# Transformer layer: two SwiGLU blocks around sixteen-head attention, fp32 weights split

A Trainium2 kernel in raw Bass, and a series of changes to it. Each change is traced through the code, then its result is given.

SP loads weight pieces into the slots of `raw`. ScalarE copies each half piece into one of four `whi` slots, the vector engine writes the remainder to `wlo`, and the tensor engine forms three products per half. `weights_hi`, `weights_lo` and `weights_used` count these halves, so a half's number h fixes its slot h % 4 and the value each engine waits for. Each feed-forward block runs eleven column units: unit 0 multiplies directly, and units 1 to 10 use sums of weight blocks made by `sum_t1` to `sum_t4`. Tokens and activations are turned through PSUM by `x_turn` and `act_turn`, and only semaphores order the engines against each other.

## The inputs

The reference program's inputs, by name, type and shape:

~~~text
x: float32 [1, 256, 2048]
ffn1_norm: float32 [1, 2048]
ffn1_w_in: float32 [1, 2048, 11008]
ffn1_w_out: float32 [1, 5504, 2048]
mix_norm: float32 [1, 2048]
w_in: float32 [1, 2048, 6152]
q_norm_a: float32 [1, 128]
k_norm_a: float32 [1, 128]
q_norm_b: float32 [1, 128]
k_norm_b: float32 [1, 128]
forget_bias: float32 [1, 8]
rel_bias_table: float32 [32, 8]
w_out: float32 [1, 2048, 2048]
ffn2_norm: float32 [1, 2048]
ffn2_w_in: float32 [1, 2048, 11008]
ffn2_w_out: float32 [1, 5504, 2048]
~~~

## The kernel

This version passes the check below. Parts that the changes do not touch are left out, as marked.

~~~python
import math
from contextlib import ExitStack
import numpy as np
import concourse.bass as bass
from concourse import mybir
P = 128
D_MODEL, SEQ, HEAD_DIM = 2048, 256, 128
D_FF = ((8 * D_MODEL // 3 + 127) // 128) * 128
KT = D_MODEL // P
FT = D_FF // P
TB = SEQ // P
H_A = H_B = 8
N_HEADS = H_A + H_B
D_A = H_A * HEAD_DIM
EPS = 1e-6
SCALE = HEAD_DIM ** -0.5
MASKED = -1e30
NUM_BUCKETS, MAX_DISTANCE = 32, 2048
PATTERNS = ((128, 1), (512, 4), (2048, 16))
VEC = 384
W = 512
UNITS = -(-D_FF // W)
UNIT_W = [min(W, D_FF - W * j) for j in range(UNITS)]
IN_HALVES = KT // 2
N_OUT = D_MODEL // W
PASSES = 2
GROUPS = N_HEADS // 4
N_QKV = 3 * GROUPS
RAW_SLOTS, QKV_RAW_SLOTS, SLOTS, ACT_SLOTS = 6, 3, 4, 4
ACT_PAIRS = -(-FT // 2)
T1, B11, G0, T2, B21, T3, G1, B22, T4, U0 = 0, 2, 4, 6, 8, 10, 12, 14, 16, 18
UNIT_HALVES = 22
LOAD = {"B11": 0, "B12": 1, "B22": 2, "G0": 3, "B21": 4, "G1": 5, "U0": 6, "U1": 7}
IN, OUT = [0, 0], [0, 0]
IN_LEN = 2 * IN_HALVES + UNIT_HALVES * (UNITS - 1)
OUT[0] = IN[0] + IN_LEN
QKV = OUT[0] + PASSES * FT
WO = QKV + N_QKV * IN_HALVES
IN[1] = WO + N_OUT * IN_HALVES
OUT[1] = IN[1] + IN_LEN
END = OUT[1] + PASSES * FT
IN_P, OUT_P = [0, 0], [0, 0]
OUT_P[0] = 8 * UNITS
QKV_P = OUT_P[0] + PASSES * ACT_PAIRS
WO_P = QKV_P + N_QKV * 4
IN_P[1] = WO_P + N_OUT * 4
OUT_P[1] = IN_P[1] + 8 * UNITS
END_P = OUT_P[1] + PASSES * ACT_PAIRS
def unit_half(u, j):
    return IN[u] + (2 * IN_HALVES + UNIT_HALVES * (j - 1) if j else 0)
def raw_slot(n):
    for first, slots in ((OUT_P[1], RAW_SLOTS), (IN_P[1], RAW_SLOTS), (QKV_P, QKV_RAW_SLOTS), (OUT_P[0], RAW_SLOTS), (0, RAW_SLOTS)):
        if n >= first:
            return (n - first) % slots
RAW_FULL = {}
for _n in range(END_P):
    RAW_FULL[_n] = 16 * (1 + sum(1 for _m in range(_n) if raw_slot(_m) == raw_slot(_n)))
WO_ORDER = ([(0, i) for i in range(6)] + [(1, i) for i in range(6)] + [(0, 6), (0, 7), (1, 6), (1, 7)]
            + [(n, i) for n in (2, 3) for i in range(IN_HALVES)])
WO_DONE = [13, 15, 23, 31]
def logit_slot(head):
    return IN_HALVES * (3 * (head // 4) + 2) + 5 + 2 * (head % 4)
def layer(nc, io, out):
    f32, f32r = mybir.dt.float32, mybir.dt.float32r
    ALU, ACT, AX = mybir.AluOpType, mybir.ActivationFunctionType, mybir.AxisListType
    ctx = ExitStack()
    with ctx:
        place = [-(-nc.sbuf_base // 512) * 512]
        def sb(name, shape, dtype=f32):
            size = -(-int(np.prod(shape[1:])) * 4 // 32) * 32
            t = nc.alloc_sbuf_tensor_at(name, shape, dtype, offset=place[0])
            place[0] += size
            return t
# ... lines 74 to 139 left out
        bank = [ctx.enter_context(nc.psum_tensor(f"bank{i}", [P, W], f32)) for i in range(8)]
# ... lines 141 to 143 left out
        vec_dram = nc.dram_tensor("bias_vector", (1, H_A * VEC), f32).ap()
        scratch = nc.dram_tensor("bias_vectors", (P, H_A * VEC), f32).ap()
        def unit_banks(j):
            return (bank[6], bank[7], bank[2], bank[3]) if j % 2 else (bank[0], bank[1], bank[2], bank[3])
        def x_turn_banks(s, n):
            if s == 0:
                return bank[4:6] if n % 2 == 0 else bank[6:8]
            if s == 1:
                return out_banks[n]
            return bank[4:6] if n == 3 else bank[0:2]
        def act_turn_banks(j):
            return bank[2:4] if j == UNITS - 1 else bank[4:6]
        def sem(name):
            return ctx.enter_context(nc.semaphore(name))
        raw_full = [sem(f"raw_full{s}") for s in range(RAW_SLOTS)]
        def piece_half(n, i, n_el):
            return raw[:, raw_slot(n), i * n_el:(i + 1) * n_el]
        def s_sum(f):
            k, b = ((4, 1), (0, 0), (0, 1), (4, 0))[f]
            return xg[:, k:k + 4, b * P:(b + 1) * P]
        def act_slot(u, c, p):
            return ((PASSES * u + c) * ACT_PAIRS + p) % ACT_SLOTS
# ... lines 166 to 189 left out
        block = ctx.enter_context(nc.Block())
        @block.sync
        def _(sp):
            def free(n):
                for u in range(2):
                    if IN_P[u] <= n < OUT_P[u]:
                        j, i = (n - IN_P[u]) // 8, (n - IN_P[u]) % 8
                        if j == 0:
                            return weights_lo, IN[u] + 2 * i + 2
                        if i in (LOAD["B11"], LOAD["B21"]):
                            return sums_done, 4 * ((UNITS - 1) * u + j)
                        last = {LOAD["B12"]: T3, LOAD["B22"]: B22, LOAD["G0"]: G0, LOAD["G1"]: G1, LOAD["U0"]: U0, LOAD["U1"]: U0 + 2}[i]
                        return weights_lo, unit_half(u, j) + last + 2
                    end = (QKV_P, END_P)[u]
                    if OUT_P[u] <= n < end:
                        c, q = (n - OUT_P[u]) // ACT_PAIRS, (n - OUT_P[u]) % ACT_PAIRS
                        return weights_lo, OUT[u] + FT * c + min(2 * q + 2, FT)
                return weights_lo, QKV + 2 * (n - QKV_P) + 2
            def piece(n, src, tiles, w):
                slot = raw_slot(n)
                before = [m for m in range(n) if raw_slot(m) == slot]
                if before:
                    sem_free, value = free(before[-1])
                    sp.wait_ge(sem_free, value)
                sp.dma_start(raw[:, slot, 0:tiles * w].rearrange("p (k f) -> p k f", k=tiles), src).then_inc(raw_full[slot], 16)
# ... lines 215 to 277 left out
            def x_power(s):
                pool.wait_ge(xms_ready, s + 1)
                pool.tensor_tensor(rstd[:, s, :], xms[:, s, :], neg_half[:, 0:TB], ALU.pow).then_inc(rstd_ready, 1)
# ... lines 281 to 304 left out
        def _(pe):
            mm = nc.tensor.matmul
            def half(h, banks, ks, w, stationary, k_total):
                pe.wait_ge(weights_lo, h + 1)
                slot = h % SLOTS
                for i, k in enumerate(ks):
                    hi, lo = whi[:, slot, i * w:(i + 1) * w], wlo[:, slot, i * w:(i + 1) * w]
                    for b in range(TB):
# ... lines 313 to 315 left out
                        last = mm(banks[b][:, 0:w], stationary[:, k, 1, tok], hi, start=False, stop=k == k_total - 1,
                                  skip_group_check=True)
                last.then_inc(weights_used, 1)
            def x_turn(s, n):
                if s:
                    pe.wait_ge(x_updated, 8 * (s - 1) + 2 * (n + 1))
                else:
                    pe.wait_ge(x_loaded[n], 16)
                before = 16 * s + 4 * (n if s else n - 1)
                if before > 0:
                    pe.wait_ge(x_ready, before)
                banks = x_turn_banks(s, n)
                for i in range(4):
                    for b in range(TB):
                        last = nc.tensor.transpose(banks[i // 2][:, (i % 2) * SEQ + b * P:(i % 2) * SEQ + (b + 1) * P],
                                                   x[:, b, (4 * n + i) * P:(4 * n + i + 1) * P], ident[:])
                last.then_inc(x_psum, 1)
            def act_turn(u, j):
                pe.wait_ge(act_f_done, 2 * (UNITS * u + j + 1))
                if UNITS * u + j:
                    pe.wait_ge(act_copied, ACT_PAIRS * u + 2 * j)
                banks = act_turn_banks(j)
                for i in range(UNIT_W[j] // P):
                    for b in range(TB):
                        last = nc.tensor.transpose(banks[i // 2][:, (i % 2) * SEQ + b * P:(i % 2) * SEQ + (b + 1) * P],
                                                   gset[:, j % 2, b, i * P:(i + 1) * P], ident[:])
                last.then_inc(act_psum, 1)
            def small_products():
                pe.wait_ge(gains2_loaded, 6 * 16)
                rows = 2 * KT + 4
                nc.tensor.transpose(bank[6][:, 0:rows], gain_rows2[:], ident[0:rows, 0:rows]).then_inc(gains_psum, 1)
                pe.wait_ge(vec_loaded, 48)
                mm(bank[7][0:H_A, 0:VEC], table[:], one_hot[:], start=True, stop=True).then_inc(vec_psum, 1)
            def form(h, bank_out, stationary, w, start):
                for i in range(2):
                    pe.wait_ge(weights_lo, h + i + 1)
                    slot = (h + i) % SLOTS
                    for k in range(2):
                        hi, lo = whi[:, slot, k * w:(k + 1) * w], wlo[:, slot, k * w:(k + 1) * w]
                        st_hi, st_lo = stationary(2 * i + k, 0), stationary(2 * i + k, 1)
                        mm(bank_out[:, 0:w], st_hi, hi, start=start and i == 0 and k == 0, stop=False, skip_group_check=True)
                        mm(bank_out[:, 0:w], st_hi, lo, start=False, stop=False, skip_group_check=True)
                        last = mm(bank_out[:, 0:w], st_lo, hi, start=False, stop=i == 1 and k == 1, skip_group_check=True)
                    last.then_inc(weights_used, 1)
            def plain(h, k, banks, starts, w, last_k):
                pe.wait_ge(weights_lo, h + 1)
                slot = h % SLOTS
                for i in range(2):
                    hi, lo = whi[:, slot, i * w:(i + 1) * w], wlo[:, slot, i * w:(i + 1) * w]
                    for b in range(TB):
                        tok = slice(b * P, (b + 1) * P)
                        mm(banks[b][:, 0:w], xs[:, k + i, 0, tok], hi, start=starts[b] and k + i == 0, stop=False, skip_group_check=True)
                        mm(banks[b][:, 0:w], xs[:, k + i, 0, tok], lo, start=False, stop=False, skip_group_check=True)
                        last = mm(banks[b][:, 0:w], xs[:, k + i, 1, tok], hi, start=False, stop=k + i == last_k, skip_group_check=True)
                last.then_inc(weights_used, 1)
            def plain_unit(u):
                Y, V, Z, X = unit_banks(0)
                base, w, s = IN[u], UNIT_W[0], 2 * u
                for hh in range(IN_HALVES):
                    if u == 0 and hh % 2 == 0:
                        x_turn(0, hh // 2)
                    pe.wait_ge(x_ready, 16 * s + 2 * hh + 2)
                    plain(base + hh, 2 * hh, (Z, X), (True, True), w, KT - 1)
                    if u == 0 and hh == 7:
                        small_products()
                    if u == 1 and hh == 2:
                        x_turn(2, 3)
                for hh in range(IN_HALVES):
                    plain(base + IN_HALVES + hh, 2 * hh, (V, Y), (True, True), w, KT - 1)
            def unit(u, j):
                Y, V, Z, X = unit_banks(j)
                base, w, first = unit_half(u, j), UNIT_W[j], (UNITS - 1) * u + j - 1
                blk0, blk1 = slice(0, P), slice(P, 2 * P)
                if j == 1:
                    pe.wait_ge(silu_done, 2 * (UNITS * u + 1))
                    pe.wait_ge(s_ready, 4 * (u + 1))
                    if u == 0:
                        pe.wait_ge(vec_ready, 1)
                else:
                    pe.wait_ge(gate_added, 2 * first)
                form(base + T1, Z, lambda k, t: sf[:, 0, k, t, :], w, True)
                form(base + B11, Y, lambda k, t: xs[:, 8 + k, t, blk0], w, True)
                pe.wait_ge(copied, 3 * first + 1)
                for i in range(2):
                    plain(base + G0 + i, 2 * i, (Z, X), (False, True), w, -1)
                pe.wait_ge(copied, 3 * first + 2)
                form(base + T2, Y, lambda k, t: sf[:, 1, k, t, :], w, False)
                act_turn(u, j - 1)
                form(base + B21, V, lambda k, t: xs[:, 12 + k, t, blk0], w, True)
                pe.wait_ge(copied, 3 * first + 3)
                form(base + T3, Y, lambda k, t: sf[:, 2, k, t, :], w, False)
                for i in range(2):
                    plain(base + G1 + i, 4 + 2 * i, (Z, X), (False, False), w, 7)
                form(base + B22, Z, lambda k, t: sf[:, 3, k, t, :], w, False)
                pe.wait_ge(w_done, first + 1)
                form(base + T4, Y, lambda k, t: xs[:, 12 + k, t, blk1], w, False)
                for i in range(4):
                    plain(base + U0 + i, 2 * i, (V, Y), (False, False), w, 7)
            def ffn_out(u):
                for c in range(PASSES):
                    banks = out_banks[2 * c:2 * c + 2]
                    pe.wait_ge(act_copied, ACT_PAIRS * u + (2 * UNITS if c else 2 * (UNITS - 1)))
                    for k in range(FT):
                        h = OUT[u] + FT * c + k
                        slot, a = h % SLOTS, act_slot(u, c, k // 2)
                        pe.wait_ge(aw_ready, ACT_PAIRS * (PASSES * u + c) + k // 2 + 1)
                        pe.wait_ge(weights_lo, h + 1)
                        for b in range(TB):
                            tok = slice(b * P, (b + 1) * P)
                            st_hi, st_lo = aw_hi[:, a, k % 2, tok], aw_lo[:, a, k % 2, tok]
                            for i in range(2):
# ... lines 427 to 429 left out
                                last = mm(banks[i][b][:], st_lo, hi, start=False, stop=k == FT - 1, skip_group_check=True)
                        last.then_inc(weights_used, 1)
                        if c == 0 and k == 3:
                            act_turn(u, UNITS - 1)
                        if c == 1 and u == 0 and k in (4, 8):
                            x_turn(1, k // 4 - 1)
            def qk_turn(m, r):
                pe.wait_ge(qn_ready, 2 * (m + 1))
                if m or r:
                    pe.wait_ge(qkT_ready, 2 * m + r)
                for i in range(2):
                    for b in range(TB):
                        last = nc.tensor.transpose(turn_bank[:, i * SEQ + b * P:i * SEQ + (b + 1) * P],
                                                   qn[:, b, (2 * r + i) * P:(2 * r + i + 1) * P], ident[:])
                last.then_inc(qk_psum, 1)
            def forget_product():
                pe.wait_ge(wf_ready, 1)
                for b in range(TB):
                    tok = slice(b * P, (b + 1) * P)
                    at = b * 2 * H_B
                    for k in range(KT):
# ... lines 451 to 453 left out
                        last = mm(o_bank[:, at + H_B:at + 2 * H_B], xs[:, k, 0, tok], wf_lo[:, k, :], start=False, stop=k == KT - 1,
                                  skip_group_check=True)
                last.then_inc(f_psum, 1)
            def forget_sums():
                pe.wait_ge(nlf_ready, 1)
                pe.wait_ge(mixer_loaded, 5 * 16)
                mm(o_bank[:, 0:H_B], upper[:, 0, 0:P], nlf[:, 0, :], start=True, stop=True, skip_group_check=True)
                mm(o_bank[:, H_B:2 * H_B], upper[:, 0, P:SEQ], nlf[:, 0, :], start=True, stop=False, skip_group_check=True)
                mm(o_bank[:, H_B:2 * H_B], upper[:, 1, P:SEQ], nlf[:, 1, :], start=False, stop=True,
                   skip_group_check=True).then_inc(ncum_psum, 1)
            def forget_rows(pair):
                for h in (2 * pair, 2 * pair + 1):
                    bank = (logit_bank, probT_bank)[h % 2]
                    if h > 1:
                        pe.wait_ge(d_built, h - 1)
                    mm(bank[:, 0:SEQ], nlf[:, 0, h:h + 1].to_broadcast([P, P]), upper[:, 0, :], start=True, stop=False,
                       skip_group_check=True)
                    mm(bank[:, P:SEQ], nlf[:, 1, h:h + 1].to_broadcast([P, P]), upper[:, 1, P:SEQ], start=False, stop=True,
                       skip_group_check=True).then_inc(row_psum, 1)
# ... lines 473 to 482 left out
            def prob_turn(head):
                pe.wait_ge(prob_ready, head + 1)
                if head:
                    pe.wait_ge(probT_ready, head)
                for c in range(3):
                    last = nc.tensor.transpose(probT_bank[:, c * P:(c + 1) * P], pnorm[:, head % 2, c * P:(c + 1) * P], ident[:])
                last.then_inc(probT_psum, 1)
            def weighted(head):
                g, col = head // 4, (head % 4) * P
# ... lines 492 to 522 left out
            def qkv():
                for t in range(IN_HALVES * N_QKV):
                    c, hh = t // IN_HALVES, t % IN_HALVES
                    if c == 0:
                        pe.wait_ge(x_ready, 16 + max(8, 2 * hh + 2))
                    half(QKV + t, acc[c % 2], (2 * hh, 2 * hh + 1), W, xs, KT)
                    between(t)
# ... lines 530 to 533 left out
                    pe.wait_ge(mix_ready, 2 * i + 2)
                    half(WO + p, acc[n % 2], (2 * i, 2 * i + 1), W, mix, N_HEADS)
                    between(QKV - QKV + IN_HALVES * N_QKV + p)
                    for c in range(3):
                        if p == WO_DONE[c] + 3:
                            x_turn(2, c)
            pe.wait_ge(gains_loaded, 16)
            pe.wait_ge(ident_ready, 1)
            nc.tensor.transpose(bank[0][:, 0:KT], gain_rows[:], ident[0:KT, 0:KT]).then_inc(gains_psum, 1)
            plain_unit(0)
            for j in range(1, UNITS):
                unit(0, j)
            ffn_out(0)
            qkv()
            out_projection()
            plain_unit(1)
            for j in range(1, UNITS):
                unit(1, j)
            ffn_out(1)
        @block.scalar
        def _(act_e):
            A = nc.scalar.activation
            def loaded(n):
                act_e.wait_ge(raw_full[raw_slot(n)], RAW_FULL[n])
            def split(h, src, n_el):
                if h >= SLOTS:
                    act_e.wait_ge(weights_used, h - SLOTS + 1)
                A(whi[:, h % SLOTS, 0:n_el], src, ACT.Copy).then_inc(weights_hi, 1)
            def mixer_split(t):
                n = QKV_P + t // 2
                loaded(n)
                split(QKV + t, piece_half(n, t % 2, 2 * W), 2 * W)
            def x_split_hi(s, n):
                act_e.wait_ge(x_psum, 4 * s + n + 1)
                banks = x_turn_banks(s, n)
                for i in range(4):
                    k = 4 * n + i
                    A(xs[:, k, 0, :], banks[i // 2][:, (i % 2) * SEQ:(i % 2 + 1) * SEQ], ACT.Copy,
                      scale=gains[:, 16 * s + k:16 * s + k + 1]).then_inc(x_hi, 1)
# ... lines 573 to 581 left out
            def silu(u, j):
                Y, V, Z, X = unit_banks(j)
                w, s = UNIT_W[j], j % 2
                act_e.wait_ge(rstd_ready, 2 * u + 1)
                if j == 0:
                    act_e.wait_ge(weights_used, IN[u] + IN_HALVES)
                else:
                    act_e.wait_ge(gate_added, 2 * ((UNITS - 1) * u + j))
                for b in range(TB):
                    src = (Z, X)[b][:, 0:w] if j == 0 else gset[:, s, b, 0:w]
                    A(gset[:, s, b, 0:w], src, ACT.Silu, scale=rstd[:, 2 * u, b:b + 1]).then_inc(silu_done, 1)
            def act_copy(u, j):
                act_e.wait_ge(act_psum, UNITS * u + j + 1)
                if u == 0 and j == 5:
                    act_e.wait_ge(vec_stored, 16)
                tiles, banks = UNIT_W[j] // P, act_turn_banks(j)
                for i in range(0, tiles, 2):
                    n = min(2, tiles - i)
                    A(act[:, 4 * j + i:4 * j + i + n, :], banks[i // 2][:, 0:n * SEQ].rearrange("p (k s) -> p k s", k=n),
                      ACT.Copy).then_inc(act_copied, 1)
            def act_window_hi(u, c, p):
                tiles = min(2, FT - 2 * p)
                act_e.wait_ge(act_copied, ACT_PAIRS * u + p + 1)
                if p >= ACT_SLOTS:
                    act_e.wait_ge(weights_used, OUT[u] + FT * c + 2 * (p - ACT_SLOTS) + 2)
                elif c:
                    act_e.wait_ge(weights_used, OUT[u] + FT)
                else:
                    act_e.wait_ge(weights_used, unit_half(u, UNITS - 1) + B22 + 2)
                A(aw_hi[:, act_slot(u, c, p), 0:tiles, :], act[:, 2 * p:2 * p + tiles, :], ACT.Copy).then_inc(aw_hi_ready, 1)
            def store(n, b=None):
                act_e.wait_ge(x_updated, 8 * 2 + 2 * n + (2 if b is None else b + 1))
                if b is None:
                    act_e.dma_start(out[0].rearrange("(b p) d -> p b d", p=P)[:, :, n * W:(n + 1) * W],
                                    x[:, :, n * W:(n + 1) * W]).then_inc(stored, 16)
                else:
                    act_e.dma_start(out[0, b * P:(b + 1) * P, n * W:(n + 1) * W], x[:, b, n * W:(n + 1) * W]).then_inc(stored, 16)
            def plain_unit(u):
                w2 = 2 * UNIT_W[0]
                for i in range(2 * IN_HALVES):
                    n = IN_P[u] + i // 2
                    if u == 0 and i in (0, 2, 4, 6):
                        x_split_hi(0, i // 2)
                    loaded(n)
                    split(IN[u] + i, piece_half(n, i % 2, w2), w2)
                    if u == 0 and i >= 7 and i < 11:
                        x_squares(0, i - 7)
                    if u == 1 and i == 6:
                        x_squares(2, 3)
                    if u == 1 and i == 7:
                        x_split_hi(2, 3)
                    if i == 12:
                        silu(u, 0)
                    if i == 13:
                        for f in range(4):
                            act_e.wait_ge(s_summed, 4 * u + (1, 3, 3, 4)[f])
                            A(sf[:, f, :, 0, :], s_sum(f), ACT.Copy).then_inc(s_hi, 1)
            def unit(u, j):
                Y, V, Z, X = unit_banks(j)
                base, n, w, s = unit_half(u, j), IN_P[u] + 8 * j, UNIT_W[j], j % 2
                first, w2 = (UNITS - 1) * u + j - 1, 2 * w
                act_e.wait_ge(sums_done, 4 * first + 1)
                for i in range(2):
                    split(base + T1 + i, tsum[:, i * w2:(i + 1) * w2], w2)
                loaded(n + LOAD["B11"])
                for i in range(2):
                    split(base + B11 + i, piece_half(n + LOAD["B11"], i, w2), w2)
                loaded(n + LOAD["G0"])
                split(base + G0, piece_half(n + LOAD["G0"], 0, w2), w2)
                act_e.wait_ge(weights_used, base + T1 + 2)
                A(gset[:, s, 1, 0:w], Z[:, 0:w], ACT.Copy).then_inc(copied, 1)
                split(base + G0 + 1, piece_half(n + LOAD["G0"], 1, w2), w2)
                act_e.wait_ge(sums_done, 4 * first + 3)
                split(base + T2, piece_half(n + LOAD["B11"], 0, w2), w2)
                act_e.wait_ge(weights_used, base + B11 + 2)
                act_e.wait_ge(act_f_done, 2 * (UNITS * u + j))
                A(p1s[:, 0:w], Y[:, 0:w], ACT.Copy).then_inc(copied, 1)
                split(base + T2 + 1, piece_half(n + LOAD["B11"], 1, w2), w2)
                loaded(n + LOAD["B21"])
                for i in range(2):
                    split(base + B21 + i, piece_half(n + LOAD["B21"], i, w2), w2)
                split(base + T3, piece_half(n + LOAD["B12"], 0, w2), w2)
                act_e.wait_ge(weights_used, base + T2 + 2)
                A(gset[:, s, 0, 0:w], Y[:, 0:w], ACT.Copy).then_inc(copied, 1)
                split(base + T3 + 1, piece_half(n + LOAD["B12"], 1, w2), w2)
                act_copy(u, j - 1)
                loaded(n + LOAD["G1"])
                for i in range(2):
                    split(base + G1 + i, piece_half(n + LOAD["G1"], i, w2), w2)
                loaded(n + LOAD["B22"])
                for i in range(2):
                    split(base + B22 + i, piece_half(n + LOAD["B22"], i, w2), w2)
                act_e.wait_ge(sums_done, 4 * first + 4)
                for i in range(2):
                    split(base + T4 + i, tsum[:, i * w2:(i + 1) * w2], w2)
                loaded(n + LOAD["U0"])
                for i in range(2):
                    split(base + U0 + i, piece_half(n + LOAD["U0"], i, w2), w2)
                loaded(n + LOAD["U1"])
                split(base + U0 + 2, piece_half(n + LOAD["U1"], 0, w2), w2)
                silu(u, j)
                split(base + U0 + 3, piece_half(n + LOAD["U1"], 1, w2), w2)
# ... lines 684 to 702 left out
            def head_squares(m):
                c = 3 * (m // 2) + m % 2
                act_e.wait_ge(weights_used, QKV + IN_HALVES * (c + 1))
                if m:
                    act_e.wait_ge(hss_ready, m)
# ... lines 708 to 721 left out
            def copy_v(g):
                c = 3 * g + 2
                act_e.wait_ge(weights_used, QKV + IN_HALVES * (c + 1))
                if g:
                    act_e.wait_ge(o_psum, 4 * g)
                for b in range(TB):
                    A(vN[:, b, :], acc[c % 2][b][:], ACT.Copy, scale=rstd[:, 1, b:b + 1]).then_inc(v_ready, 1)
            def exps(head):
                act_e.wait_ge(nmax_ready, head + 1)
                q = head % 2
                for b in range(TB):
                    c = slice(b * P, b * P + (b + 1) * P)
                    last = A(prob[:, q, c], prob[:, q, c], ACT.Exp, bias=nmx[:, q, b:b + 1],
                             **({"accum_out": den[:, q, b:b + 1]} if head >= H_A else {}))
                last.then_inc(exp_ready, 1)
            def copy_probT(head):
                act_e.wait_ge(probT_psum, head + 1)
                A(probT[:, head % 2, :], probT_bank[:, 0:3 * P], ACT.Copy).then_inc(probT_ready, 1)
            def mix_split_hi(head):
                act_e.wait_ge(o_psum, head + 1)
                A(mix[:, head, 0, :], o_bank[:, 0:SEQ], ACT.Copy).then_inc(mix_hi, 1)
# ... lines 743 to 805 left out
        def _(dve):
            V = nc.vector
            def split(h, src, n_el):
                dve.wait_ge(weights_hi, h + 1)
                V.tensor_tensor(wlo[:, h % SLOTS, 0:n_el], src, whi[:, h % SLOTS, 0:n_el].bitcast(f32),
                                ALU.subtract).then_inc(weights_lo, 1)
            def mixer_split(t):
                split(QKV + t, piece_half(QKV_P + t // 2, t % 2, 2 * W), 2 * W)
            def x_split_lo(s, n):
                banks = x_turn_banks(s, n)
                for i in range(4):
                    k = 4 * n + i
                    dve.wait_ge(x_hi, 16 * s + 4 * n + 2 * (i // 2) + 2)
                    V.scalar_tensor_tensor(xs[:, k, 1, :], banks[i // 2][:, (i % 2) * SEQ:(i % 2 + 1) * SEQ],
                                           gains[:, 16 * s + k:16 * s + k + 1], xs[:, k, 0, :].bitcast(f32),
                                           ALU.mult, ALU.subtract).then_inc(x_ready, 1)
            def form_inputs(u):
                dve.wait_ge(x_ready, 16 * (2 * u + 1))
                V.tensor_tensor(xg[:], xs[:, KT // 2:KT, 0, :].bitcast(f32), xs[:, KT // 2:KT, 1, :].bitcast(f32),
                                ALU.add).then_inc(xg_ready, 1)
            def form_sums(u):
                dve.wait_ge(xg_ready, u + 1)
                A11, A21, A12, A22 = xg[:, 0:4, 0:P], xg[:, 0:4, P:2 * P], xg[:, 4:8, 0:P], xg[:, 4:8, P:2 * P]
                V.tensor_tensor(A22, A21, A22, ALU.add).then_inc(s_summed, 1)
                dve.wait_ge(s_summed, 4 * u + 1)
                V.tensor_tensor(A21, A11, A21, ALU.subtract).then_inc(s_summed, 1)
# ... lines 832 to 834 left out
            def form_splits(u):
                for f in range(4):
                    dve.wait_ge(s_hi, 4 * u + f + 1)
                    V.tensor_tensor(sf[:, f, :, 1, :], s_sum(f), sf[:, f, :, 0, :].bitcast(f32), ALU.subtract).then_inc(s_ready, 1)
            def x_stats(s):
                dve.wait_ge(ss_done, 8 * (s + 1))
                V.reduce_sum(xss[:, s, :], ss4[:, s, :, :], AX.X).then_inc(xss_ready, 1)
                dve.wait_ge(xss_ready, s + 1)
                V.tensor_scalar(xms[:, s, :], xss[:, s, :], 1.0 / D_MODEL, EPS, ALU.mult, ALU.add).then_inc(xms_ready, 1)
            def x_update(done, banks, n, factor):
                dve.wait_ge(weights_used, done)
                for b in range(TB):
                    V.scalar_tensor_tensor(x[:, b, n * W:(n + 1) * W], banks[b][:], factor, x[:, b, n * W:(n + 1) * W],
                                           ALU.mult, ALU.add).then_inc(x_updated, 1)
            def swiglu(u, j):
                Y, V_, Z, X = unit_banks(j)
                U, w, s = UNITS * u + j, UNIT_W[j], j % 2
                dve.wait_ge(weights_used, unit_half(u, j + 1) if j + 1 < UNITS else OUT[u])
                dve.wait_ge(rstd_ready, 2 * u + 1)
                dve.wait_ge(silu_done, 2 * U + 2)
                V.scalar_tensor_tensor(gset[:, s, 1, 0:w], Y[:, 0:w], rstd[:, 2 * u, 1:2], gset[:, s, 1, 0:w],
                                       ALU.mult, ALU.mult).then_inc(act_f_done, 1)
                if j:
                    V.tensor_tensor(p1s[:, 0:w], V_[:, 0:w], p1s[:, 0:w], ALU.add).then_inc(c11_done, 1)
                    dve.wait_ge(c11_done, (UNITS - 1) * u + j)
                up0 = p1s if j else V_
                V.scalar_tensor_tensor(gset[:, s, 0, 0:w], up0[:, 0:w], rstd[:, 2 * u, 0:1], gset[:, s, 0, 0:w],
                                       ALU.mult, ALU.mult).then_inc(act_f_done, 1)
            def act_window_lo(u, c, p):
                tiles, a = min(2, FT - 2 * p), act_slot(u, c, p)
                dve.wait_ge(aw_hi_ready, ACT_PAIRS * (PASSES * u + c) + p + 1)
                V.tensor_tensor(aw_lo[:, a, 0:tiles, :], act[:, 2 * p:2 * p + tiles, :], aw_hi[:, a, 0:tiles, :].bitcast(f32),
                                ALU.subtract).then_inc(aw_ready, 1)
            def small_values():
# ... lines 869 to 875 left out
                dve.wait_ge(vec_psum, 1)
                V.tensor_tensor(vec[:], bank[7][0:H_A, 0:VEC], vec_mask[:], ALU.add).then_inc(vec_ready, 1)
            def full(n):
                dve.wait_ge(raw_full[raw_slot(n)], RAW_FULL[n])
            def whole(n, w):
                return raw[:, raw_slot(n), 0:4 * w]
            def sum_t1(u, j):
                n, w = IN_P[u] + 8 * j, UNIT_W[j]
                full(n + LOAD["B11"])
                full(n + LOAD["B12"])
                if j > 1:
                    dve.wait_ge(weights_lo, unit_half(u, j - 1) + T4 + 2)
                V.tensor_tensor(tsum[:, 0:4 * w], whole(n + LOAD["B12"], w), whole(n + LOAD["B11"], w),
                                ALU.subtract).then_inc(sums_done, 1)
            def sum_t3(u, j):
                n, w = IN_P[u] + 8 * j, UNIT_W[j]
                full(n + LOAD["B22"])
                dve.wait_ge(sums_done, 4 * ((UNITS - 1) * u + j - 1) + 1)
                V.tensor_tensor(whole(n + LOAD["B12"], w), whole(n + LOAD["B22"], w), whole(n + LOAD["B12"], w),
                                ALU.subtract).then_inc(sums_done, 1)
            def sum_t2(u, j):
                n, w = IN_P[u] + 8 * j, UNIT_W[j]
                dve.wait_ge(sums_done, 4 * ((UNITS - 1) * u + j - 1) + 2)
                dve.wait_ge(weights_lo, unit_half(u, j) + B11 + 2)
                V.tensor_tensor(whole(n + LOAD["B11"], w), whole(n + LOAD["B12"], w), whole(n + LOAD["B11"], w),
                                ALU.add).then_inc(sums_done, 1)
            def sum_t4(u, j):
                n, w = IN_P[u] + 8 * j, UNIT_W[j]
                dve.wait_ge(sums_done, 4 * ((UNITS - 1) * u + j - 1) + 3)
                V.tensor_tensor(tsum[:, 0:4 * w], whole(n + LOAD["B21"], w), whole(n + LOAD["B11"], w),
                                ALU.subtract).then_inc(sums_done, 1)
            def plain_unit(u):
                w2 = 2 * UNIT_W[0]
                for i in range(2 * IN_HALVES):
                    if u == 0 and i in (0, 2, 4, 6):
                        x_split_lo(0, i // 2)
                    split(IN[u] + i, piece_half(IN_P[u] + i // 2, i % 2, w2), w2)
                    if u == 1 and i == 3:
                        x_update(IN[1], acc[1], 3, 1.0)
                    if u == 1 and i == 7:
                        x_split_lo(2, 3)
                    if i == 11:
                        x_stats(2 * u)
                        form_inputs(u)
                        form_sums(u)
                    if i == 13:
                        form_splits(u)
                    if u == 0 and i == 14:
                        small_values()
                sum_t1(u, 1)
                sum_t3(u, 1)
            def unit(u, j):
                Y, V_, Z, X = unit_banks(j)
                base, n, w, s = unit_half(u, j), IN_P[u] + 8 * j, UNIT_W[j], j % 2
                first, w2 = (UNITS - 1) * u + j - 1, 2 * w
                for i in range(2):
                    split(base + T1 + i, tsum[:, i * w2:(i + 1) * w2], w2)
                split(base + B11, piece_half(n + LOAD["B11"], 0, w2), w2)
                swiglu(u, j - 1)
                split(base + B11 + 1, piece_half(n + LOAD["B11"], 1, w2), w2)
                sum_t2(u, j)
                for i in range(2):
                    split(base + G0 + i, piece_half(n + LOAD["G0"], i, w2), w2)
                for i in range(2):
                    split(base + T2 + i, piece_half(n + LOAD["B11"], i, w2), w2)
                for i in range(2):
                    split(base + B21 + i, piece_half(n + LOAD["B21"], i, w2), w2)
                for i in range(2):
                    split(base + T3 + i, piece_half(n + LOAD["B12"], i, w2), w2)
                sum_t4(u, j)
                for i in range(2):
                    split(base + G1 + i, piece_half(n + LOAD["G1"], i, w2), w2)
                split(base + B22, piece_half(n + LOAD["B22"], 0, w2), w2)
                dve.wait_ge(weights_used, base + T3 + 2)
                dve.wait_ge(copied, 3 * first + 1)
                V.tensor_tensor(gset[:, s, 1, 0:w], Y[:, 0:w], gset[:, s, 1, 0:w], ALU.add).then_inc(w_done, 1)
                split(base + B22 + 1, piece_half(n + LOAD["B22"], 1, w2), w2)
                for i in range(2):
                    split(base + T4 + i, tsum[:, i * w2:(i + 1) * w2], w2)
                split(base + U0, piece_half(n + LOAD["U0"], 0, w2), w2)
                dve.wait_ge(weights_used, base + B22 + 2)
                dve.wait_ge(copied, 3 * first + 3)
                V.tensor_tensor(gset[:, s, 0, 0:w], Z[:, 0:w], gset[:, s, 0, 0:w], ALU.add).then_inc(gate_added, 1)
                dve.wait_ge(w_done, first + 1)
                V.tensor_tensor(gset[:, s, 1, 0:w], X[:, 0:w], gset[:, s, 1, 0:w], ALU.add).then_inc(gate_added, 1)
                split(base + U0 + 1, piece_half(n + LOAD["U0"], 1, w2), w2)
                if j + 1 < UNITS:
                    sum_t1(u, j + 1)
                split(base + U0 + 2, piece_half(n + LOAD["U1"], 0, w2), w2)
                split(base + U0 + 3, piece_half(n + LOAD["U1"], 1, w2), w2)
                if j + 1 < UNITS:
                    sum_t3(u, j + 1)
            def ffn_out(u):
                for c in range(PASSES):
                    for k in range(FT):
                        if c == 0 and k == 3:
                            swiglu(u, UNITS - 1)
                        if c and k == 3:
# ... lines 974 to 983 left out
            def head_sums(m):
                dve.wait_ge(sq_done, 2 * (m + 1))
                V.reduce_sum(hss[:], sq[:].rearrange("p b (i d) -> p b i d", i=4), AX.X).then_inc(hss_ready, 1)
                dve.wait_ge(hss_ready, m + 1)
                V.tensor_scalar(hms[:], hss[:], 1.0 / HEAD_DIM, EPS, ALU.mult, ALU.add).then_inc(hms_ready, 1)
            def head_norm(m):
                c = 3 * (m // 2) + m % 2
# ... lines 991 to 1000 left out
            def forget_gate():
                dve.wait_ge(f_copied, 1)
                V.tensor_tensor(f_r[:], o_bank[:, 0:2 * TB * H_B].rearrange("p (b a h) -> p b a h", b=TB, a=2)[:, :, 0, :],
                                f_low[:], ALU.add).then_inc(f_added, 1)
                dve.wait_ge(f_added, 1)
                for b in range(TB):
                    V.scalar_tensor_tensor(f_z[:, b, :], f_r[:, b, :], rstd[:, 1, b:b + 1], f_bias[:],
                                           ALU.mult, ALU.add).then_inc(f_z_ready, 1)
                dve.wait_ge(f_z_ready, 2)
                V.scalar_tensor_tensor(f_m[:], f_z[:], -1.0, f_z[:], ALU.mult, ALU.min).then_inc(f_m_ready, 1)
                V.tensor_scalar(f_r[:], f_z[:], -1.0, 0.0, ALU.mult, ALU.max).then_inc(f_m_ready, 1)
            def forget_tiles(pair):
                if pair == 0:
# ... lines 1014 to 1017 left out
                for h in (2 * pair, 2 * pair + 1):
                    dve.wait_ge(row_psum, h + 1)
                    for b in range(TB):
                        lo, hi = b * P, b * P + (b + 1) * P
                        last = V.scalar_tensor_tensor(dmat[:, H_A + h, lo:hi], (logit_bank, probT_bank)[h % 2][:, 0:(b + 1) * P],
                                                      ncum[:, b, h:h + 1], causal[:, lo:hi], ALU.subtract, ALU.add)
                    last.then_inc(d_built, 1)
            def softmax_max(head):
                q = head % 2
                dve.wait_ge(logit_psum, head + 1)
                if head > 1:
                    dve.wait_ge(prob_ready, head - 1)
                V.tensor_tensor(prob[:, q, :], logit_bank[:, 0:3 * P], dmat[:, head, :], ALU.add).then_inc(logit_ready, 1)
                dve.wait_ge(logit_ready, head + 1)
                for b in range(TB):
                    last = V.reduce_max(mx[:, q, b:b + 1], prob[:, q, b * P:b * P + (b + 1) * P], AX.X)
                last.then_inc(max_ready, 1)
                dve.wait_ge(max_ready, head + 1)
                V.tensor_scalar(nmx[:, q, :], mx[:, q, :], -1.0, None, ALU.mult).then_inc(nmax_ready, 1)
# ... lines 1037 to 1054 left out
            def mix_split_lo(head):
                dve.wait_ge(mix_hi, head + 1)
                V.tensor_tensor(mix[:, head, 1, :], o_bank[:, 0:SEQ], mix[:, head, 0, :].bitcast(f32), ALU.subtract).then_inc(mix_ready, 1)
# ... lines 1058 to 1113 left out
def buckets():
    d = np.arange(SEQ, dtype=np.float32)
    exact = NUM_BUCKETS // 2
    large = exact + (np.log(np.maximum(d, np.float32(1)) / np.float32(exact)) / np.float32(math.log(MAX_DISTANCE / exact))
                     * np.float32(NUM_BUCKETS - exact)).astype(np.int32)
    return np.where(np.arange(SEQ) < exact, np.arange(SEQ), np.minimum(large, NUM_BUCKETS - 1))
# ... lines 1120 to 1135 left out
def kernel(**inputs):
# ... lines 1137 to 1140 left out
    io = {name: nc.dram_tensor(name, a.shape, mybir.dt.from_np(a.dtype), kind="ExternalInput").ap() for name, a in arrays.items()}
    out = nc.dram_tensor("out", (1, SEQ, D_MODEL), mybir.dt.float32, kind="ExternalOutput").ap()
# ... lines 1143 to 1146 left out
~~~

## The check

Each version is built for the chip and then run in the instruction-level simulator with its race detector on. The run must end, and the outputs must be finite and agree with the reference within bounds. A version can fail by a data race (a PSUM bank conflict among them), a semaphore race, a deadlock, NaN or inf, wrong values, a read of memory that it has not written, or a refusal by the build. The simulator fills memory that was never written with NaN and refuses most reads of bytes that still belong to an earlier tile.

## Change 1, to the kernel above

~~~diff
--- before.py
+++ after.py
@@ -372,10 +372,10 @@
                 Y, V, Z, X = unit_banks(0)
                 base, w, s = IN[u], UNIT_W[0], 2 * u
                 for hh in range(IN_HALVES):
-                    if u == 0 and hh % 2 == 0:
-                        x_turn(0, hh // 2)
                     pe.wait_ge(x_ready, 16 * s + 2 * hh + 2)
                     plain(base + hh, 2 * hh, (Z, X), (True, True), w, KT - 1)
+                    if u == 0 and hh < 3:
+                        x_turn(0, hh + 1)
                     if u == 0 and hh == 7:
                         small_products()
                     if u == 1 and hh == 2:
@@ -395,12 +395,12 @@
                     pe.wait_ge(gate_added, 2 * first)
                 form(base + T1, Z, lambda k, t: sf[:, 0, k, t, :], w, True)
                 form(base + B11, Y, lambda k, t: xs[:, 8 + k, t, blk0], w, True)
+                act_turn(u, j - 1)
                 pe.wait_ge(copied, 3 * first + 1)
                 for i in range(2):
                     plain(base + G0 + i, 2 * i, (Z, X), (False, True), w, -1)
                 pe.wait_ge(copied, 3 * first + 2)
                 form(base + T2, Y, lambda k, t: sf[:, 1, k, t, :], w, False)
-                act_turn(u, j - 1)
                 form(base + B21, V, lambda k, t: xs[:, 12 + k, t, blk0], w, True)
                 pe.wait_ge(copied, 3 * first + 3)
                 form(base + T3, Y, lambda k, t: sf[:, 2, k, t, :], w, False)
@@ -540,6 +540,7 @@
             pe.wait_ge(gains_loaded, 16)
             pe.wait_ge(ident_ready, 1)
             nc.tensor.transpose(bank[0][:, 0:KT], gain_rows[:], ident[0:KT, 0:KT]).then_inc(gains_psum, 1)
+            x_turn(0, 0)
             plain_unit(0)
             for j in range(1, UNITS):
                 unit(0, j)
@@ -907,8 +908,8 @@
             def plain_unit(u):
                 w2 = 2 * UNIT_W[0]
                 for i in range(2 * IN_HALVES):
-                    if u == 0 and i in (0, 2, 4, 6):
-                        x_split_lo(0, i // 2)
+                    if u == 0 and i in (0, 2, 3, 4):
+                        x_split_lo(0, max(0, i - 1))
                     split(IN[u] + i, piece_half(IN_P[u] + i // 2, i % 2, w2), w2)
                     if u == 1 and i == 3:
                         x_update(IN[1], acc[1], 3, 1.0)
@@ -933,35 +934,36 @@
                 split(base + B11, piece_half(n + LOAD["B11"], 0, w2), w2)
                 swiglu(u, j - 1)
                 split(base + B11 + 1, piece_half(n + LOAD["B11"], 1, w2), w2)
+                split(base + G0, piece_half(n + LOAD["G0"], 0, w2), w2)
                 sum_t2(u, j)
-                for i in range(2):
-                    split(base + G0 + i, piece_half(n + LOAD["G0"], i, w2), w2)
+                split(base + G0 + 1, piece_half(n + LOAD["G0"], 1, w2), w2)
                 for i in range(2):
                     split(base + T2 + i, piece_half(n + LOAD["B11"], i, w2), w2)
-                for i in range(2):
-                    split(base + B21 + i, piece_half(n + LOAD["B21"], i, w2), w2)
+                split(base + B21, piece_half(n + LOAD["B21"], 0, w2), w2)
+                sum_t4(u, j)
+                split(base + B21 + 1, piece_half(n + LOAD["B21"], 1, w2), w2)
                 for i in range(2):
                     split(base + T3 + i, piece_half(n + LOAD["B12"], i, w2), w2)
-                sum_t4(u, j)
                 for i in range(2):
                     split(base + G1 + i, piece_half(n + LOAD["G1"], i, w2), w2)
-                split(base + B22, piece_half(n + LOAD["B22"], 0, w2), w2)
                 dve.wait_ge(weights_used, base + T3 + 2)
                 dve.wait_ge(copied, 3 * first + 1)
                 V.tensor_tensor(gset[:, s, 1, 0:w], Y[:, 0:w], gset[:, s, 1, 0:w], ALU.add).then_inc(w_done, 1)
-                split(base + B22 + 1, piece_half(n + LOAD["B22"], 1, w2), w2)
-                for i in range(2):
-                    split(base + T4 + i, tsum[:, i * w2:(i + 1) * w2], w2)
+                for i in range(2):
+                    split(base + B22 + i, piece_half(n + LOAD["B22"], i, w2), w2)
+                split(base + T4, tsum[:, 0:w2], w2)
+                dve.wait_ge(weights_used, base + G1 + 2)
+                dve.wait_ge(w_done, first + 1)
+                V.tensor_tensor(gset[:, s, 1, 0:w], X[:, 0:w], gset[:, s, 1, 0:w], ALU.add).then_inc(gate_added, 1)
+                split(base + T4 + 1, tsum[:, w2:2 * w2], w2)
                 split(base + U0, piece_half(n + LOAD["U0"], 0, w2), w2)
                 dve.wait_ge(weights_used, base + B22 + 2)
                 dve.wait_ge(copied, 3 * first + 3)
                 V.tensor_tensor(gset[:, s, 0, 0:w], Z[:, 0:w], gset[:, s, 0, 0:w], ALU.add).then_inc(gate_added, 1)
-                dve.wait_ge(w_done, first + 1)
-                V.tensor_tensor(gset[:, s, 1, 0:w], X[:, 0:w], gset[:, s, 1, 0:w], ALU.add).then_inc(gate_added, 1)
                 split(base + U0 + 1, piece_half(n + LOAD["U0"], 1, w2), w2)
+                split(base + U0 + 2, piece_half(n + LOAD["U1"], 0, w2), w2)
                 if j + 1 < UNITS:
                     sum_t1(u, j + 1)
-                split(base + U0 + 2, piece_half(n + LOAD["U1"], 0, w2), w2)
                 split(base + U0 + 3, piece_half(n + LOAD["U1"], 1, w2), w2)
                 if j + 1 < UNITS:
                     sum_t3(u, j + 1)
~~~

The change issues the first x_turn calls and act_turn earlier on the tensor engine and reorders the vector engine's x_split_lo, split, sum and gset additions, leaving ScalarE's order alone. Two things are to be checked: whether the B21 slot of raw is refilled only after both halves are split, given sum_t4's new place, and whether the x_hi waits in plain_unit close no cycle with ScalarE's order.

`free` admits the next piece to a B21 slot at `sums_done` 4·(10u + j), which `sum_t4` brings, and `sum_t4` now stands between the two B21 splits. With six slots that next piece is, counted from `IN_P[u]`, number 8j + 10, the next unit's B22. Pieces go in rising number, as `RAW_FULL` and `before[-1]` count them, so SP has already waited for piece 8j + 8, which takes the old B22 slot at `weights_lo` base + 16. For unit 10, the piece before takes the B12 slot at base + 12. Both exceed base + 10, the second B21 split, which itself waited for `weights_hi` base + 10. Both halves are read first.

`x_turn` 1, 2 and 3 now follow products 0, 1 and 2. The vector engine wants turn 2's `x_hi` before split 3 and turn 3's before split 4. Turn 2 needs `weights_lo` 2 and `x_ready` 4; turn 3 needs `weights_lo` 3 and `x_ready` 8, all given by splits 0 to 2 and turns 0 and 1. ScalarE issues splits 0 to 3 before asking for `x_psum` 3, and of the products splits 4 and 5 need only 0 and 1. Every wait points to earlier work.

Verdict: it passes the check.

Result: the version passed the check.

## Change 2, to the kernel above

~~~diff
--- before.py
+++ after.py
@@ -400,7 +400,6 @@
                     plain(base + G0 + i, 2 * i, (Z, X), (False, True), w, -1)
                 pe.wait_ge(copied, 3 * first + 2)
                 form(base + T2, Y, lambda k, t: sf[:, 1, k, t, :], w, False)
-                act_turn(u, j - 1)
                 form(base + B21, V, lambda k, t: xs[:, 12 + k, t, blk0], w, True)
                 pe.wait_ge(copied, 3 * first + 3)
                 form(base + T3, Y, lambda k, t: sf[:, 2, k, t, :], w, False)
@@ -540,6 +539,7 @@
             pe.wait_ge(gains_loaded, 16)
             pe.wait_ge(ident_ready, 1)
             nc.tensor.transpose(bank[0][:, 0:KT], gain_rows[:], ident[0:KT, 0:KT]).then_inc(gains_psum, 1)
+            x_turn(0, 0)
             plain_unit(0)
             for j in range(1, UNITS):
                 unit(0, j)
~~~

The change takes the act_turn call out of the tensor engine's unit and adds a call x_turn(0, 0) ahead of plain_unit(0). Two things are to be checked: whether act_psum reaches each value that act_copy waits for, and whether x_psum counts exactly one turn per group of x tiles, so that x_split_hi reads only banks whose transposes are complete.

`act_turn` ends in `last.then_inc(act_psum, 1)`, and `act_copy(0, 0)` in ScalarE's `unit(0, 1)` waits for `act_psum` 1. The tensor engine's `unit` made this turn for units 0 to 9 and now makes none, so ScalarE would park there. That point lies behind all 16 splits of `plain_unit(0)`; the other place comes first.

`plain_unit(0)` still calls `x_turn(0, hh // 2)` at hh = 0, 2, 4 and 6. Group 0 is therefore turned twice, both times into `bank[4:6]`, and `x_psum` is 2 before product 0. `x_split_hi(0, 1)` waits for `x_psum` 2, then reads `bank[6]`. Its first writer, `x_turn(0, 1)`, stands behind products 0 and 1, and product 1 needs `weights_lo` 2, the vector engine's split after ScalarE's split 1.

ScalarE goes from split 1 straight to `x_split_hi(0, 1)`, so it reads `bank[6]` before any transpose has reached it. The repeat also rewrites `bank[4:6]` unordered against `x_split_hi(0, 0)`; `bank[6]` holds nothing written at all.

Verdict: it reads memory that it has not written, or goes out of bounds.

Result: the version read memory that it had not written, or went out of bounds.

~~~text
RuntimeError: Attempt to read data for psum tensor bank6 (id: 7) accessed memory that's uninitialized
~~~

## Change 3, on top of change 1

~~~diff
--- before.py
+++ after.py
@@ -606,7 +606,7 @@
                 if p >= ACT_SLOTS:
                     act_e.wait_ge(weights_used, OUT[u] + FT * c + 2 * (p - ACT_SLOTS) + 2)
                 elif c:
-                    act_e.wait_ge(weights_used, OUT[u] + FT)
+                    act_e.wait_ge(weights_used, OUT[u] + min(2 * (ACT_PAIRS - ACT_SLOTS + p) + 2, FT))
                 else:
                     act_e.wait_ge(weights_used, unit_half(u, UNITS - 1) + B22 + 2)
                 A(aw_hi[:, act_slot(u, c, p), 0:tiles, :], act[:, 2 * p:2 * p + tiles, :], ACT.Copy).then_inc(aw_hi_ready, 1)
@@ -621,8 +621,8 @@
                 w2 = 2 * UNIT_W[0]
                 for i in range(2 * IN_HALVES):
                     n = IN_P[u] + i // 2
-                    if u == 0 and i in (0, 2, 4, 6):
-                        x_split_hi(0, i // 2)
+                    if u == 0 and i in (0, 2, 3, 4):
+                        x_split_hi(0, max(0, i - 1))
                     loaded(n)
                     split(IN[u] + i, piece_half(n, i % 2, w2), w2)
                     if u == 0 and i >= 7 and i < 11:
@@ -652,12 +652,12 @@
                 act_e.wait_ge(weights_used, base + T1 + 2)
                 A(gset[:, s, 1, 0:w], Z[:, 0:w], ACT.Copy).then_inc(copied, 1)
                 split(base + G0 + 1, piece_half(n + LOAD["G0"], 1, w2), w2)
-                act_e.wait_ge(sums_done, 4 * first + 3)
-                split(base + T2, piece_half(n + LOAD["B11"], 0, w2), w2)
                 act_e.wait_ge(weights_used, base + B11 + 2)
                 act_e.wait_ge(act_f_done, 2 * (UNITS * u + j))
                 A(p1s[:, 0:w], Y[:, 0:w], ACT.Copy).then_inc(copied, 1)
-                split(base + T2 + 1, piece_half(n + LOAD["B11"], 1, w2), w2)
+                act_e.wait_ge(sums_done, 4 * first + 3)
+                for i in range(2):
+                    split(base + T2 + i, piece_half(n + LOAD["B11"], i, w2), w2)
                 loaded(n + LOAD["B21"])
                 for i in range(2):
                     split(base + B21 + i, piece_half(n + LOAD["B21"], i, w2), w2)
@@ -665,13 +665,13 @@
                 act_e.wait_ge(weights_used, base + T2 + 2)
                 A(gset[:, s, 0, 0:w], Y[:, 0:w], ACT.Copy).then_inc(copied, 1)
                 split(base + T3 + 1, piece_half(n + LOAD["B12"], 1, w2), w2)
-                act_copy(u, j - 1)
                 loaded(n + LOAD["G1"])
                 for i in range(2):
                     split(base + G1 + i, piece_half(n + LOAD["G1"], i, w2), w2)
                 loaded(n + LOAD["B22"])
                 for i in range(2):
                     split(base + B22 + i, piece_half(n + LOAD["B22"], i, w2), w2)
+                act_copy(u, j - 1)
                 act_e.wait_ge(sums_done, 4 * first + 4)
                 for i in range(2):
                     split(base + T4 + i, tsum[:, i * w2:(i + 1) * w2], w2)
~~~

On ScalarE, the change gives the second pass's first act_window_hi calls a per-pair weights_used value, issues x_split_hi earlier, puts both T2 splits after the p1s copy and act_copy after the B22 splits. Two things are to be checked: whether that value covers the last matmul reading the reused aw_hi and aw_lo slot, and whether the later act_copy closes no cycle of waits through act_copied.

`act_slot` is a running index modulo 4 with 22 pairs a pass, so pair p of pass 1 takes the slot of pair 18 + p of pass 0. `ffn_out` reads pair q at k = 2q and 2q + 1, and product k raises `weights_used` to `OUT[u]` + k + 1. The new values for p = 0 to 3 are `OUT[u]` + 38, 40, 42 and 43, the ends of pairs 18 to 21; pair 21 has only k = 42. The Trainium skill's TensorE page has matmuls complete in program order, so all earlier reads are over too. `act_window_lo` writes `aw_lo` after `aw_hi_ready`, so the same wait covers it.

`act_copy(u, j - 1)` waits for `act_psum` 11u + j, raised right after the B11 form. ScalarE arrives after split base + 15, which needs `weights_used` base + 12, the T3 products; their `copied` and splits were issued earlier. The tensor engine's takers of `act_copied` come later: `act_turn(u, j)` in unit j + 1 wants 22u + 2j, and the first pass of `ffn_out` wants 22u + 20, the ten calls' total. Nothing ahead of `act_copy` depends on either.

Verdict: it passes the check.

Result: the version passed the check.

## Change 4, on top of change 3

~~~diff
--- before.py
+++ after.py
@@ -196,9 +196,9 @@
                         j, i = (n - IN_P[u]) // 8, (n - IN_P[u]) % 8
                         if j == 0:
                             return weights_lo, IN[u] + 2 * i + 2
-                        if i in (LOAD["B11"], LOAD["B21"]):
+                        if i == LOAD["B11"]:
                             return sums_done, 4 * ((UNITS - 1) * u + j)
-                        last = {LOAD["B12"]: T3, LOAD["B22"]: B22, LOAD["G0"]: G0, LOAD["G1"]: G1, LOAD["U0"]: U0, LOAD["U1"]: U0 + 2}[i]
+                        last = {LOAD["B21"]: B21, LOAD["B12"]: T3, LOAD["B22"]: B22, LOAD["G0"]: G0, LOAD["G1"]: G1, LOAD["U0"]: U0, LOAD["U1"]: U0 + 2}[i]
                         return weights_lo, unit_half(u, j) + last + 2
                     end = (QKV_P, END_P)[u]
                     if OUT_P[u] <= n < end:
~~~

The change makes the reuse of a B21 slot of raw wait for weights_lo at the second B21 split, where it waited for the unit's last sums_done. Two things are to be checked: whether sum_t4 has finished reading B21 when weights_lo reaches that value, and whether the value also covers both engines' reads of both halves where the slot numbering restarts at OUT_P[u].

B21 is 8, so for j up to 9 the next piece in its slot, `IN_P[u]` + 8j + 10, waits for `weights_lo` base + 10. The vector engine's queue holds the first B21 split (base + 9), then `sum_t4`, then the second split (base + 10). The Trainium skill's PSUM page calls the VectorE queue a strict FIFO and has an engine instruction's increment fire when that instruction completes. `sum_t4` has therefore read all of `whole(n + LOAD["B21"], w)` before the second split completes, and that split's increment is the one waited for.

`OUT_P[0]` is 88, which restarts at slot 0. The last earlier piece there is 84 = 8·10 + 4, unit 10's B21, and `free(84)` gives `weights_lo` 214 + 10 = 224. For u = 1, piece 284 follows 280 and waits for 664 + 10 = 674. Such a count needs both vector splits, and the second waited for `weights_hi` of the same value, so ScalarE's two splits are counted as well. With w = 384 the halves are columns 0 to 767 and 768 to 1535, exactly `sum_t4`'s range. `sum_t1`, `sum_t2` and `sum_t3` name only B11, B12 and B22, so no reader is left out.

Verdict: it passes the check.

Result: the version passed the check.

## Change 5, to the kernel above

~~~diff
--- before.py
+++ after.py
@@ -949,19 +949,21 @@
                 dve.wait_ge(weights_used, base + T3 + 2)
                 dve.wait_ge(copied, 3 * first + 1)
                 V.tensor_tensor(gset[:, s, 1, 0:w], Y[:, 0:w], gset[:, s, 1, 0:w], ALU.add).then_inc(w_done, 1)
-                split(base + B22 + 1, piece_half(n + LOAD["B22"], 1, w2), w2)
-                for i in range(2):
-                    split(base + T4 + i, tsum[:, i * w2:(i + 1) * w2], w2)
+                for i in range(2):
+                    split(base + B22 + i, piece_half(n + LOAD["B22"], i, w2), w2)
+                split(base + T4, tsum[:, 0:w2], w2)
+                dve.wait_ge(weights_used, base + G1 + 2)
+                dve.wait_ge(w_done, first + 1)
+                V.tensor_tensor(gset[:, s, 1, 0:w], X[:, 0:w], gset[:, s, 1, 0:w], ALU.add).then_inc(gate_added, 1)
+                split(base + T4 + 1, tsum[:, w2:2 * w2], w2)
                 split(base + U0, piece_half(n + LOAD["U0"], 0, w2), w2)
                 dve.wait_ge(weights_used, base + B22 + 2)
                 dve.wait_ge(copied, 3 * first + 3)
                 V.tensor_tensor(gset[:, s, 0, 0:w], Z[:, 0:w], gset[:, s, 0, 0:w], ALU.add).then_inc(gate_added, 1)
-                dve.wait_ge(w_done, first + 1)
-                V.tensor_tensor(gset[:, s, 1, 0:w], X[:, 0:w], gset[:, s, 1, 0:w], ALU.add).then_inc(gate_added, 1)
                 split(base + U0 + 1, piece_half(n + LOAD["U0"], 1, w2), w2)
+                split(base + U0 + 2, piece_half(n + LOAD["U1"], 0, w2), w2)
                 if j + 1 < UNITS:
                     sum_t1(u, j + 1)
-                split(base + U0 + 2, piece_half(n + LOAD["U1"], 0, w2), w2)
                 split(base + U0 + 3, piece_half(n + LOAD["U1"], 1, w2), w2)
                 if j + 1 < UNITS:
                     sum_t3(u, j + 1)
~~~

On the vector engine, the change puts a loop over both B22 halves after the w_done addition, moves the X addition between the two T4 splits, and moves sum_t1 after the third U0 split. Two things are to be checked: whether weights_lo rises exactly once for each weight half in unit, and whether X holds its final sum when weights_used reaches base + G1 + 2.

The kernel's `split(base + B22, piece_half(n + LOAD["B22"], 0, w2), w2)` stands ahead of `dve.wait_ge(weights_used, base + T3 + 2)`, and the diff leaves it there. The new loop issues the same split again at i = 0. In `unit(0, 1)` base is 16, so this is h = 30, slot 2 of `wlo`, written twice. Between the writes stand waits for `weights_used` 28 and `copied` 1. The first reaches back to the T3 halves, `weights_lo` 28; the second is older. The first write is reported by `weights_lo` 31, which the vector engine does not await between them, and `weights_hi` 31 admits both.

Queue order does not hold the second write until the first has finished, so the two are unordered. The second is also unordered against the B22 form, which reads slot 2 from `weights_lo` 31 on. `weights_lo` rises three times for two halves, so the form's second half, waiting for 32, is released before slot 3 holds it.

X is started by the G0 halves and finished by G1 with `last_k` 7; half base + 13 raises `weights_used` to base + 14, and U0 goes to `(V, Y)`. That place holds; the doubled write of `wlo` decides.

Verdict: it fails with a data race.

Result: the version failed with a data race.

~~~text
RaceCondition: Single-core race (core 0)
WRITE(wlo_53) without proper synchronization with prior op WRITE(wlo_53) which is DVE instruction #69, but this WRITE is only synchronized with DVE instructions through #65.
Prior Instruction I-13434 : DVE TensorTensor wait:S[weights_hi]>=31 out=[dt.float32r@wlo_53_set+2048:[[4096, 128], [1, 1024]]] in=[dt.float32@raw_54_set+8192:[[12288, 128], [1, 1024]], dt.float32@whi_52_set+2048:[[4096, 128], [1, 1024]]] op=AluOpType.subtract  update:S[weights_lo]++1
Current Instruction I-13439 : DVE TensorTensor wait:S[weights_hi]>=31 out=[dt.float32r@wlo_53_set+2048:[[4096, 128], [1, 1024]]] in=[dt.float32@raw_54_set+8192:[[12288, 128], [1, 1024]], dt.float32@whi_52_set+2048:[[4096, 128], [1, 1024]]] op=AluOpType.subtract  update:S[weights_lo]++1
~~~
